# A change to a kernel

A Trainium2 kernel in raw Bass. Each change is traced through the code before it is run; then its result is given, and at the end why.

## The inputs

From the reference program:

~~~python
D_MODEL = 1024
BATCH = 1
SEQ = 256
DEPTH = 1
NORM_EPS = 1e-6
N_BRANCHES = 4
BRANCH_WIDTH = 512
D_FF = 4 * D_MODEL
Q_BLOCK = 128
DN_HEADS = 4
DN_HEAD_DIM = 128
DN_CONV = 4
DN_CHUNK = 64
MLA_HEADS = 4
MLA_Q_RANK = 256
MLA_KV_RANK = 128
MLA_NOPE = 128
MLA_ROPE = 64
MLA_V = 128
MLA_QK_DIM = MLA_NOPE + MLA_ROPE
ROPE_THETA = 10000.0
SG_GROUPS = 4
SG_GROUP_DIM = 128
SG_CHUNK = 128
FOX_HEADS = 4
FOX_HEAD_DIM = 128
IN_SPLITS = (
    3 * DN_HEADS * DN_HEAD_DIM,
    DN_HEADS * DN_HEAD_DIM,
    DN_HEADS,
    DN_HEADS,
    MLA_Q_RANK,
    MLA_KV_RANK,
    MLA_ROPE,
    SG_GROUPS * SG_GROUP_DIM,
    SG_GROUPS * SG_GROUP_DIM,
    3 * FOX_HEADS * FOX_HEAD_DIM,
    FOX_HEADS,
    N_BRANCHES * D_MODEL,
)
D_IN = sum(IN_SPLITS)
DEPTH_2 = 2
PLE_DIM = 256
N_EVEN = (DEPTH_2 + 1) // 2
N_ODD = DEPTH_2 // 2
SSD_HEADS = 16
SSD_HEAD_DIM = 64
SSD_INNER = SSD_HEADS * SSD_HEAD_DIM
SSD_GROUPS = 2
SSD_HPG = SSD_HEADS // SSD_GROUPS
SSD_STATE = 128
def setup_inputs(seed=0):
    out = dict(first_inputs(seed))
    for name, value in second_inputs(seed + 1).items():
        if name != "x":
            out[name + "_2"] = value
    return out
def setup_inputs(seed=0):
    import zlib
    import numpy as np
    out = dict(_drawn_inputs(seed))
    spreads = {}
    factors = {'mla_q_norm_g': 5.233,
     'mla_kv_norm_g': 3.37,
     'mla_qk_q_g': 5.053,
     'mla_qk_k_g': 5.242,
     'fox_q_norm_g': 4.035,
     'fox_k_norm_g': 4.323,
     'ssd_conv_b_2': 8.0,
     'ssd_d_2': 47.886,
     'ssd_norm_w_2': 200.0,
     'b_qkv_2': 8.0,
     'attn_sinks_2': 8.0,
     'b_o_2': 5.099,
     'b_ple_gate_2': 8.0,
     'dn_a_log': 32.6,
     'sg_v_norm_g': 3.476,
     'dn_dt_bias': 8.0,
     'dn_out_norm_g': 3.189}
    for name, (base, spread) in spreads.items():
        noise = np.random.default_rng([zlib.crc32(name.encode()), seed]).standard_normal(out[name].shape)
        drawn = base * np.exp(spread * noise) if base else spread * noise
        out[name] = jnp.asarray(drawn.astype(out[name].dtype))
    for name, factor in factors.items():
        out[name] = (out[name] * factor).astype(out[name].dtype)
    return out
~~~

## The kernel

This version passes the check below. Parts that the changes do not touch are left out, as marked.

~~~python
from contextlib import ExitStack
import numpy as np
import concourse.bass as bass
from concourse import mybir
F32 = mybir.dt.float32
F32R = mybir.dt.float32r
I32 = mybir.dt.int32
ACT = mybir.ActivationFunctionType
ALU = mybir.AluOpType
AX_X = mybir.AxisListType.X
P = 128
TOK = 256
NT = TOK // P
# ... lines 14 to 20 left out
MLA_QR, MLA_KVR, NOPE, ROPE = 256, 128, 128, 64
QK = NOPE + ROPE
# ... lines 23 to 52 left out
def gemm_plan():
    g = []
    for j, n in enumerate(("dq", "dk", "dv")):
# ... lines 56 to 116 left out
        first, k0 = len(units), k0[0] if k0 else 0
# ... lines 118 to 123 left out
TURNS = (("x0", KD), ("x1", KD), ("oa", 4), ("cqkv", 3), ("merged", KD), ("x2", KD), ("x3", KD), ("p0", 2), ("y", KD),
# ... lines 125 to 134 left out
def const_table():
    i = np.arange(P)
    same = (i[:, None] // 64) == (i[None, :] // 64)
    parts = {
        "eps6": np.full((P, 1), 1e-6),
        "eps5": np.full((P, 1), 1e-5),
        "freq": np.broadcast_to(
            (np.float32(10000.0) ** (-np.arange(0, ROPE, 2, dtype=np.float32) / ROPE))[None], (P, ROPE // 2)),
        "ident": np.eye(P),
        "tri64": (i[:, None] <= i[None, :]) & same,
        "blk64": same, "tri": i[:, None] <= i[None, :], "ones": np.ones((P, P)),
        "strict": i[:, None] < i[None, :],
        "causal0": np.where(i[None, :] <= i[:, None], 0.0, NEG),
        "open": np.zeros((P, P)),
        "causal1": np.where(i[None, :] <= i[:, None], 0.0, NEG),
        "prev": np.where(i[None, :] > i[:, None], 0.0, NEG),
        "causal2": np.where(i[None, :] <= i[:, None], 0.0, NEG),
    }
    r, c = i[:, None] % 64, i[None, :64]
    parts["tri64c"] = r <= c
    parts["identc"] = r == c
    for s in range(6):
# ... lines 157 to 159 left out
        parts[f"lvl{s}"] = down if s else up
    at, cols = 0, []
    for n, a in parts.items():
        CONST[n] = (at, a.shape[1])
        at += a.shape[1]
        cols.append(np.asarray(a, np.float32))
    return np.ascontiguousarray(np.concatenate(cols, axis=1))
CONST_ARRAY = const_table()
HEAD_COLS = CONST["ident"][0] + P
ROWS_A = (("norm1_g", 8), ("mla_q_norm_g", 2), ("mla_kv_norm_g", 1), ("fox_q_norm_g", 1), ("fox_k_norm_g", 1),
# ... lines 170 to 179 left out
def build(nc, a, out):
    chunks, units = gemm_plan()
    turns = turn_plan()
# ... lines 183 to 187 left out
    with ctx:
# ... lines 189 to 197 left out
        XThi, XTlo = XT[:, 0], XT[:, 1]
# ... lines 199 to 225 left out
        def acol(name, j=0):
            return colA[:, rows_a[name] + j:rows_a[name] + j + 1]
# ... lines 228 to 238 left out
        BRhi = sb("BRhi", [P, 8, TOK], F32R, m1)
        BRlo = sb("BRlo", [P, 8, TOK], F32R, m1)
# ... lines 241 to 254 left out
        ang_0 = sb("ang_0", [P, NT, ROPE // 2], where=m1)
        ang_t = sb("ang_t", [P, NT, ROPE // 2], where=m1)
# ... lines 257 to 265 left out
        dn = sb("dn", [P, 13, 1024], where=m1a)
# ... lines 267 to 350 left out
        qkv = dn[:, 4:7, :].rearrange("p a (f t) -> p (a f) t", t=TOK)
        XN1 = dn[:, 7:9, :]
        sw = dn[:, 10, 0:W].rearrange("p (g s) -> p g s", g=4)
        qT, kT = dn[:, 4, :], dn[:, 5, :]
        qT4, kT4, vT4 = (dn[:, 4 + i, :].rearrange("p (h t) -> p h t", h=4) for i in range(3))
        d_v = dn[:, 6, :]
        d_e, d_lt, d_at, d_br = (dn[:, i, 0:W] for i in (2, 1, 3, 0))
        d_egr = dn[:, 9, :]
        root_row = dn[:, 9, 0:TOK]
        still = dn[:, 11, 0:W // 2].bitcast(mybir.dt.bfloat16)
        d_kbe, d_kdec, d_vb = dn[:, 7, :], dn[:, 8, :], dn[:, 0, :]
        d_x, d_y, d_t1 = dn[:, 10, 0:W], dn[:, 11, 0:W], dn[:, 12, 0:W]
        d_u, d_w, d_vn, d_s, d_o, d_osq = (
            dn[:, 6, :], dn[:, 12, :], dn[:, 1, :], dn[:, 10, 0:W], dn[:, 5, :], dn[:, 2, :])
        acc = ctx.enter_context(nc.psum_tensor("acc", [P, 2, NT, BANK], F32))
        pm = ctx.enter_context(nc.psum_tensor("pm", [P, 4, BANK], F32))
# ... lines 367 to 370 left out
        names = """p0_in f_rows x_in x1_in id_in r_in c_in k_in w_hi w_lo w_used evac0 evac1 t_pe t_hi t_lo rstd rs_col rs_row rs_sb g_in g_col cols dn_sqh dn_sql
# ... lines 372 to 377 left out
        S = {n: sem(n) for n in names}
# ... lines 379 to 465 left out
        def _(pool):
            nc.gpsimd.memset(still[:], 1.0).then_inc(S["still"], 1)
            for u, (w, k, nk, c0, width) in enumerate(units):
                if u in (begun("fg1_4", 0), begun("fg1_5", 0)):
                    t = int(u == begun("fg1_5", 0))
                    pool.wait_ge(S["t_pe"], turns["x7"][0] + 4)
# ... lines 472 to 477 left out
        def _(act):
            seq = [0]
            def link(ins):
                seq[0] += 1
                ins.then_inc(S["act_seq"], 1)
                act.wait_ge(S["act_seq"], seq[0])
# ... lines 484 to 497 left out
            def ready(name):
                high_halves(landed(name) + AHEAD)
                act.wait_ge(S["w_used"], landed(name))
            def leave(name, out_, func=ACT.Copy):
                ready(name)
                view = accF(name) if chunks[name][5] == "F" else accT(name)
                fn(out_, view, func).then_inc(evac_at(name)[0], 1)
            def turn(name, hi, gain=None, first=0, stop=None):
                g0, n, nf = turns[name]
                for g in range(first, n if stop is None else stop):
                    k = min(2, nf - 2 * g)
                    act.wait_ge(S["t_pe"], g0 + g + 1)
                    bank = pm[:, (g0 + g) % 4, 0:k * TOK].rearrange("p (f t) -> p f t", t=TOK)
                    if gain is None:
                        fn(hi[:, 2 * g:2 * g + k, :], bank, ACT.Copy).then_inc(S["t_hi"], 1)
                    else:
                        for f in range(k):
                            last = fn(hi[:, 2 * g + f, :], bank[:, f, :], ACT.Copy, scale=gain(2 * g + f))
                        last.then_inc(S["t_hi"], 1)
            def turn_half(name, hi, t, h, bias=None):
                g = turns[name][0] + 2 * t + h
# ... lines 519 to 538 left out
            turn("x0", BRhi, lambda f: acol("norm1_g", f), stop=1)
            high_halves(1)
            turn("x0", BRhi, lambda f: acol("norm1_g", f), first=1, stop=2)
# ... lines 542 to 546 left out
            turn("x0", BRhi, lambda f: acol("norm1_g", f), first=2, stop=3)
            high_halves(3)
            turn("x0", BRhi, lambda f: acol("norm1_g", f), first=3)
            high_halves(4)
            turn("x1", XThi, lambda f: acol("norm1_g", f))
# ... lines 552 to 554 left out
            def silu(j):
                act.wait_ge(*evac_at(("dq", "dk", "dv")[j]))
                return fn(qkv[:, 4 * j:4 * j + 4, :], qkv[:, 4 * j:4 * j + 4, :], ACT.Silu)
            high_halves(landed("dk") + AHEAD)
# ... lines 559 to 562 left out
            def squares(j):
                link(silu(j))
                link(fn(d_sq(j), dn[:, 4 + j, :], ACT.Square))
                fn(head_part(BRhi, j), d_sq(j), ACT.Copy).then_inc(S["dn_sqh"], 1)
# ... lines 567 to 570 left out
            ready("abc")
# ... lines 572 to 647 left out
            turn("oa", BRhi[:, branch_tiles(0), :])
            turn("cqkv", MQhi, lambda f: acol("mla_q_norm_g", f) if f < 2 else acol("mla_kv_norm_g"))
            act.wait_ge(S["t_lo"], turns["oa"][0] + turns["oa"][1])
# ... lines 651 to 655 left out
            fn(BRhi[:, branch_tiles(2), :].rearrange("p a b -> p (a b)"),
# ... lines 657 to 664 left out
            for j in range(2):
                ready(f"ukv{j}")
# ... lines 667 to 690 left out
            for i in range(2):
                last = fn(fT[:, 4 * i:4 * i + 4, :].rearrange("p a b -> p (a b)"),
                          pm[:, 2 * i:2 * i + 2, :].rearrange("p a b -> p (a b)"), ACT.Copy,
                          scale=acol(("fox_q_norm_g", "fox_k_norm_g")[i]))
# ... lines 695 to 709 left out
            def outputs1(st):
                act.wait_ge(S["a_o"], st + 1)
                fn(heads_tiles(BRhi, st), pm[:, 2 * (st % 2), :], ACT.Copy).then_inc(S["a_hi"], 1)
# ... lines 713 to 739 left out
            turn("x2", XThi, lambda f: acol("norm2_g", f), stop=2)
            act.wait_ge(*evac_at("wo1"))
            high_halves(landed("wo1") + AHEAD)
            turn("x2", XThi, lambda f: acol("norm2_g", f), first=2)
# ... lines 744 to 822 left out
            act.wait_ge(S["t_lo"], turns["y"][0] + turns["y"][1])
# ... lines 824 to 829 left out
            def centre(t):
                for c in range(2):
                    x = pm[:, (turns["x7"][0] + 2 * t + c) % 4, :]
# ... lines 833 to 899 left out
            def queries(c):
                ready(f"aq{c}")
# ... lines 902 to 907 left out
            ready("ak")
# ... lines 909 to 944 left out
        def _(v):
            seq = [0]
            V = nc.vector
            def link(ins):
                seq[0] += 1
                ins.then_inc(S["dve_seq"], 1)
                v.wait_ge(S["dve_seq"], seq[0])
            def turn(name, hi, lo, gain=None, first=0, stop=None):
                g0, n, nf = turns[name]
                for g in range(first, n if stop is None else stop):
                    k = min(2, nf - 2 * g)
                    v.wait_ge(S["t_hi"], g0 + g + 1)
                    bank = pm[:, (g0 + g) % 4, 0:k * TOK].rearrange("p (f t) -> p f t", t=TOK)
                    if gain is None:
                        V.tensor_tensor(lo[:, 2 * g:2 * g + k, :], bank, hi[:, 2 * g:2 * g + k, :].bitcast(F32),
                                        ALU.subtract).then_inc(S["t_lo"], 1)
                    else:
                        for f in range(k):
                            last = V.scalar_tensor_tensor(
                                out=lo[:, 2 * g + f, :], in0=bank[:, f, :], scalar=gain(2 * g + f),
                                in1=hi[:, 2 * g + f, :].bitcast(F32), op0=ALU.mult, op1=ALU.subtract)
                        last.then_inc(S["t_lo"], 1)
            def turn_half(name, hi, lo, t, h, bias=None):
                g = turns[name][0] + 2 * t + h
                bank = pm[:, g % 4, :].rearrange("p (f t) -> p f t", t=P)
                part = slice(4 * h, 4 * h + 4), slice(t * P, (t + 1) * P)
                if bias is None:
                    v.wait_ge(S["t_hi"], g + 1)
                    last = V.tensor_tensor(lo[:, part[0], part[1]], bank, hi[:, part[0], part[1]].bitcast(F32),
                                           ALU.subtract)
                else:
                    v.wait_ge(S["t_hi"], turns[name][0] + 2 * h + t + 1)
                    for f in range(4):
                        last = V.scalar_tensor_tensor(out=lo[:, 4 * h + f, part[1]], in0=bank[:, f, :],
                                                      scalar=bias(4 * h + f),
                                                      in1=hi[:, 4 * h + f, part[1]].bitcast(F32),
                                                      op0=ALU.add, op1=ALU.subtract)
                last.then_inc(S["t_lo"], 1)
            def scratch(bank, n, at=0):
                return pm[:, bank, at:at + n]
            def variance(out_, sums, n, eps):
                return V.tensor_scalar(out_, sums, 1.0 / n, eps, ALU.mult, ALU.add)
            def refine(out_, r, x, y):
                link(V.tensor_tensor(y, x, r, ALU.mult))
                link(V.scalar_tensor_tensor(out=y, in0=y, scalar=-0.5, in1=r, op0=ALU.mult, op1=ALU.mult))
                return V.scalar_tensor_tensor(out=out_, in0=y, scalar=1.5, in1=r, op0=ALU.add, op1=ALU.mult)
            def half_variance(first, n, sums, count, eps, sign=1.0):
                return V.tensor_scalar(rv[:, first:first + n], sums, -0.5 * sign / count, -0.5 * sign * eps, ALU.mult, ALU.add)
            def refine_columns(first, n, sign=1.0):
                cols = [slice(c, c + 1) for c in range(first, first + n)]
                for c in cols:
                    last = V.tensor_scalar(rw[:, c], rv[:, c], rs[:, c], rs[:, c], ALU.mult, ALU.mult)
                link(last)
                for c in cols:
                    last = V.tensor_scalar(rs[:, c], rw[:, c], 1.5 * sign, rs[:, c], ALU.add, ALU.mult)
                link(last)
            def softplus_tail(x, y, n, bank, first=64, step=64):
                at = [bank[:, first + step * i:first + step * i + NT * n].rearrange("p (t h) -> p t h", t=NT) for i in range(3)]
                z, p, o = at[0:3]
                zs_, z2 = (b[:, :, 0:n] for b in (sp_z, sp_z2))
                link(V.tensor_scalar(z, y, 2.0, None, ALU.add))
                link(V.reciprocal(z, z))
                V.tensor_tensor(zs_, z, y, ALU.mult)
                link(V.tensor_tensor(p, z, y, ALU.mult))
                link(V.tensor_tensor(z2, p, zs_, ALU.mult))
                link(V.tensor_scalar(p, z2, 1.0 / 17, 1.0 / 15, ALU.mult, ALU.add))
                link(V.tensor_tensor(p, p, z2, ALU.mult))
                for k in (13, 11, 9, 7, 5, 3):
                    link(V.scalar_tensor_tensor(out=p, in0=p, scalar=1.0 / k, in1=z2, op0=ALU.add, op1=ALU.mult))
                V.tensor_scalar(sp[:, :, 0:n], x, 0.0, None, ALU.max)
                link(V.scalar_tensor_tensor(out=p, in0=p, scalar=1.0, in1=zs_, op0=ALU.add, op1=ALU.mult))
                link(V.scalar_tensor_tensor(out=o, in0=p, scalar=2.0, in1=sp[:, :, 0:n], op0=ALU.mult, op1=ALU.add))
                return o
            def heads_of(col, n=P):
                return col.rearrange("p t h -> p h t").unsqueeze(3).to_broadcast([P, 4, NT, n])
            def ht(ap):
                return ap.rearrange("p (h t s) -> p h t s", h=4, t=NT)
            v.wait_ge(S["g_col"], 1)
            V.tensor_copy(colA[:, 0:KD], acc[:, 0, 0, 0:KD]).then_inc(S["g_col"], 1)
            v.wait_ge(S["g_col"], 2)
            turn("x0", BRhi, BRlo, lambda f: acol("norm1_g", f), stop=2)
            v.wait_ge(S["rstd"], 1)
# ... lines 1027 to 1037 stand in the diff
            turn("x1", XThi, XTlo, lambda f: acol("norm1_g", f))
            v.wait_ge(S["p0_in"], 16)
            link(V.tensor_copy(posf[:], posi[:]))
            ang = pm[:, 0, 0:2 * NT * 32].rearrange("p (i t d) -> p i t d", i=2, t=NT)
            freq_pos = pm[:, 0, 2 * NT * 32:3 * NT * 32].rearrange("p (t d) -> p t d", t=NT)
            for t in range(NT):
                last = V.tensor_scalar(freq_pos[:, t], con("freq"), posf[:, t:t + 1], None, ALU.mult)
# ... lines 1045 to 1064 stand in the diff
            V.tensor_copy(colA[:, KD:n_a], pm[:, 1, KD:n_a])
            V.tensor_copy(colB[:], pm[:, 1, P:P + n_b]).then_inc(S["cols"], 1)
            v.wait_ge(S["cols"], 2)
            for j, name in enumerate(("dq", "dk", "dv")):
                v.wait_ge(S["w_used"], landed(name))
                if j == 0:
                    link(V.tensor_tensor(accF(name), accF(name), root_row.unsqueeze(1).to_broadcast([P, 4, TOK]), ALU.mult))
                elif j == 1:
                    v.wait_ge(S["s_wt"], 1)
                    V.tensor_tensor(swT[:], pm[:, 3, :].rearrange("p (g t) -> p g t", g=4),
                                    con("tri").unsqueeze(1).to_broadcast([P, 4, P]), ALU.mult)
                for back in range(4):
                    for f in range(4 * j, 4 * j + 4):
                        w, x = acol("dn_conv_w", 12 * (3 - back) + f), accF(name)[:, f % 4, 0:TOK - back]
                        if back == 0:
                            last = V.tensor_scalar(qkv[:, f, :], x, w, None, ALU.mult)
                        else:
                            last = V.scalar_tensor_tensor(out=qkv[:, f, back:], in0=x, scalar=w,
                                                          in1=qkv[:, f, back:], op0=ALU.mult, op1=ALU.add)
                    if back < 3:
                        link(last)
                last.then_inc(evac_at(name)[0], 1)
                if j > 0:
                    v.wait_ge(S["dn_sqh"], j)
                    V.tensor_tensor(head_part(BRlo, j - 1), d_sq(j - 1), head_part(BRhi, j - 1).bitcast(F32),
                                    ALU.subtract).then_inc(S["dn_sql"], 1)
            v.wait_ge(S["w_used"], landed("abc"))
            v.wait_ge(S["c_in"], 48)
            ga, gf = accT("abc")[:, :, 0:4], accT("abc")[:, :, ABC:ABC + 4]
            V.tensor_tensor(ga, ga, headv("dn_dt_bias").unsqueeze(1).to_broadcast([P, NT, 4]), ALU.add)
            link(V.scalar_tensor_tensor(out=gf, in0=gf, scalar=-1.0,
                                        in1=headv("fox_f_bias").unsqueeze(1).to_broadcast([P, NT, 4]),
                                        op0=ALU.mult, op1=ALU.subtract))
            for i, g in enumerate((ga, gf)):
                last = V.tensor_copy(logit[:, :, 4 * i:4 * i + 4], g)
            link(last)
            for i, g in enumerate((ga, gf)):
                last = V.scalar_tensor_tensor(out=sp_y[:, :, 4 * i:4 * i + 4], in0=g, scalar=-1.0,
                                              in1=logit[:, :, 4 * i:4 * i + 4], op0=ALU.mult, op1=ALU.max)
            last.then_inc(S["sp_in"], 1)
            v.wait_ge(S["sp_e"], 1)
            free = acc[:, chunks["abc"][0] % 2, 0, ABC + DN_H + 4:BANK]
            softplus = softplus_tail(logit[:, :, 0:8], sp_y[:, :, 0:8], 8, free, 0, 16)
            V.tensor_copy(nlf[:], softplus[:, :, 4:8])
            link(V.scalar_tensor_tensor(out=dng[:], in0=softplus[:, :, 0:4], scalar=-1.0,
                                        in1=ea[:].unsqueeze(1).to_broadcast([P, NT, 4]), op0=ALU.mult, op1=ALU.mult))
            plus = free[:, 0:NT * 4].rearrange("p (t h) -> p t h", t=NT)
            link(V.tensor_scalar(plus, beta[:], 1.0, None, ALU.add))
            V.reciprocal(beta[:], plus).then_inc(S["dn_g"], 1)
            v.wait_ge(S["dn_rn"], 1)
            V.scalar_tensor_tensor(out=qT, in0=pm[:, 0:2, :].rearrange("p a b -> p (a b)"), scalar=DH ** -0.5,
                                   in1=qT, op0=ALU.mult, op1=ALU.mult)
            V.tensor_tensor(kT, pm[:, 2:4, :].rearrange("p a b -> p (a b)"), kT, ALU.mult).then_inc(S["dn_qkn"], 1)
            v.wait_ge(S["dn_qkn"], 1)
            v.wait_ge(S["dn_gc"], 1)
            sums = pm[:, 0, 0:16].rearrange("p (k h) -> p k h", h=4)
            V.tensor_copy(ncs[:], pm[:, 0, 16:24].rearrange("p (t h) -> p t h", t=NT))
            link(V.tensor_copy(gcs[:, 0:2, :], sums[:, 0:2, :]))
            V.tensor_tensor(gcs[:, 2:4, :], sums[:, 2:4, :], gcs[:, 0:2, :], ALU.subtract).then_inc(S["dn_gcs"], 1)
            v.wait_ge(S["dn_rows"], 1)
# ... lines 1125 to 1142 left out
            V.tensor_tensor(by_tile(d_at), by_tile(pm[:, 1, :]), con("tri64c").unsqueeze(1).to_broadcast([P, 8, 64]),
                            ALU.mult).then_inc(S["dn_lt"], 1)
            v.wait_ge(S["dn_lt"], 2)
            V.tensor_tensor(by_tile(d_t1), by_tile(d_lt), con("lvl0").unsqueeze(1).to_broadcast([P, 8, 64]), ALU.mult)\
                .then_inc(S["dn_ml"], 1)
            v.wait_ge(S["dn_ml"], 1)
            V.tensor_tensor(by_tile(d_y), con("identc").unsqueeze(1).to_broadcast([P, 8, 64]), by_tile(d_t1),
# ... lines 1150 to 1171 left out
            for s in range(1, 6):
                v.wait_ge(S["dn_t1"], s)
                V.tensor_tensor(by_tile(d_t1).rearrange("p (a k) s -> p a k s", a=2),
                                pm[:, 0::2, 0:TOK].rearrange("p a (k s) -> p a k s", s=64),
                                con(f"lvl{s}").unsqueeze(1).unsqueeze(1).to_broadcast([P, 2, 4, 64]), ALU.mult)\
# ... lines 1177 to 1189 left out
            V.tensor_tensor(zs[:].rearrange("p t (k s) -> p t k s", s=P),
                            zs[:].rearrange("p t (k s) -> p t k s", s=P),
                            o_g[:].unsqueeze(1).unsqueeze(1).to_broadcast([P, NT, 4, P]), ALU.mult)
# ... lines 1193 to 1197 left out
            for n in range(4):
# ... lines 1199 to 1211 left out
                if n == 0:
                    V.tensor_copy(d_s, pm[:, 3, :]).then_inc(S["sc_s"], 1)
                    v.wait_ge(S["f_rn"], 1)
                    V.tensor_tensor(fx[:, :, 0:D].rearrange("p t (k d) -> p t k d", d=DH),
                                    fx[:, :, 0:D].rearrange("p t (k d) -> p t k d", d=DH),
                                    rs1[:, 0:16].rearrange("p (t k) -> p t k", t=NT).unsqueeze(3)
                                    .to_broadcast([P, NT, 8, DH]), ALU.mult).then_inc(S["f_xn"], 1)
                elif n < 3:
# ... lines 1220 to 1229 left out
                    else:
                        v.wait_ge(S["s_rn"], 1)
                        v8 = sgv[:].rearrange("p t (k d) -> p (t k) d", d=P)
                        V.tensor_tensor(v8, v8, rs1[:, 16:24].unsqueeze(2).to_broadcast([P, 8, P]), ALU.mult)\
# ... lines 1234 to 1242 left out
            link(V.tensor_tensor(o_acc, o_acc, rs[:, 0:8].unsqueeze(2).to_broadcast([P, 8, P]), ALU.mult))
# ... lines 1244 to 1247 left out
            turn("oa", BRhi[:, branch_tiles(0), :], BRlo[:, branch_tiles(0), :])
            turn("cqkv", MQhi, MQlo, lambda f: acol("mla_q_norm_g", f) if f < 2 else acol("mla_kv_norm_g"))
            V.tensor_copy(mq[:, 1, :, :, NOPE:QK],
                          abc[:, :, 8 + 3 * P:ABC].unsqueeze(2).to_broadcast([P, NT, 4, ROPE]))\
# ... lines 1252 to 1264 left out
            for g in range(4):
                half = pm[:, g // 2, (g % 2) * TOK:(g % 2 + 1) * TOK].rearrange("p (n t) -> p n t", n=NT)
                last = V.scalar_tensor_tensor(out=half, in0=half, scalar=acol("sg_v_norm_g", g),
                                              in1=s_b[:, g * P:(g + 1) * P].unsqueeze(1).to_broadcast([P, NT, P]),
# ... lines 1269 to 1281 left out
            V.tensor_tensor(BRlo[:, branch_tiles(2), :].rearrange("p a b -> p (a b)"), spatial,
                            BRhi[:, branch_tiles(2), :].rearrange("p a b -> p (a b)").bitcast(F32),
# ... lines 1284 to 1288 left out
            for i in range(2):
# ... lines 1290 to 1304 left out
                link(V.tensor_tensor(n8, q8, r8.unsqueeze(2).to_broadcast([P, 8, QK]), ALU.mult))
                g8 = m_g[:, i, :].unsqueeze(1).to_broadcast([P, 8, QK])
# ... lines 1307 to 1309 left out
                x1, x2 = n24[:, :, :, NOPE:NOPE + 32], n24[:, :, :, NOPE + 32:QK]
                cos = cs[:, 0].unsqueeze(2).to_broadcast([P, NT, 4, 32])
                sin = cs[:, 1].unsqueeze(2).to_broadcast([P, NT, 4, 32])
                V.tensor_tensor(ro[:, 0], x1, cos, ALU.mult)
                V.tensor_tensor(rt[:, 1], x2, sin, ALU.mult)
                V.tensor_tensor(ro[:, 1], x2, cos, ALU.mult)
                link(V.tensor_tensor(rt[:, 3], x1, sin, ALU.mult))
# ... lines 1317 to 1320 left out
            causal = span("causal0", "causal1").unsqueeze(1).to_broadcast([P, 2, 3 * P])
# ... lines 1322 to 1328 left out
            def weighted1(st):
# ... lines 1330 to 1332 left out
                V.tensor_tensor(pS[:, st % 2, :, 0:P], sc[:, :, 0:P], inv[:, :, 0:1].to_broadcast([P, 2, P]), ALU.mult)
                V.tensor_tensor(pS[:, st % 2, :, P:3 * P], sc[:, :, P:3 * P],
                                inv[:, :, 1:2].to_broadcast([P, 2, 2 * P]), ALU.mult).then_inc(S["a_p"], 1)
            def output_low1(st):
                v.wait_ge(S["a_hi"], st + 1)
                V.tensor_tensor(heads_tiles(BRlo, st), pm[:, 2 * (st % 2), :], heads_tiles(BRhi, st).bitcast(F32),
# ... lines 1339 to 1364 left out
            turn("x2", XThi, XTlo, lambda f: acol("norm2_g", f), stop=2)
            added("wo1", 1)
            turn("x2", XThi, XTlo, lambda f: acol("norm2_g", f), first=2)
# ... lines 1368 to 1392 left out
            def per_head(col):
                return col.unsqueeze(col.ndim).to_broadcast(list(col.shape) + [SSD_D])
            def by_head(ap):
                return ap.rearrange("p (h d) -> p h d", d=SSD_D)
            for j in range(3):
# ... lines 1398 to 1409 left out
                if j == 1:
# ... lines 1411 to 1413 left out
                    link(V.tensor_tensor(gd, gd, headv("ssd_dt_bias").unsqueeze(1).to_broadcast([P, NT, SSD_H]),
# ... lines 1415 to 1427 left out
                    V.scalar_tensor_tensor(out=da[:], in0=softplus, scalar=-1.0,
                                           in1=ea2[:].unsqueeze(1).to_broadcast([P, NT, SSD_H]),
# ... lines 1430 to 1435 left out
            V.tensor_tensor(cbm[:], pm[:, 2, :].rearrange("p (k s) -> p k s", s=P),
                            con("tri").unsqueeze(1).to_broadcast([P, 4, P]), ALU.mult)
# ... lines 1438 to 1485 left out
            def products(hb):
# ... lines 1487 to 1489 left out
                V.scalar_tensor_tensor(out=em[:, hb % 4], in0=pm[:, row_bank(hb), :].rearrange("p (r s) -> p r s", s=P),
                                       scalar=1.0, in1=cbm[:, hb // 2, :].unsqueeze(1).to_broadcast([P, 4, P]),
# ... lines 1492 to 1524 left out
            def staged(turned, t, c):
                return pm[:, (turns[turned][0] + 2 * t + c) % 4, :]
# ... lines 1527 to 1589 left out
            def feed_forward(i):
# ... lines 1591 to 1613 left out
                def gate(part, c):
# ... lines 1615 to 1617 left out
                    V.tensor_tensor(gate, gate, lnr[:, 4, cols].unsqueeze(1).to_broadcast([P, NT, W]), ALU.add)\
# ... lines 1619 to 1651 left out
            wmask = span("causal1", "causal2").unsqueeze(1).to_broadcast([P, 2, 3 * P])
            def masked(st):
                sc, neg = scores_sinks(st), attn_neg2[:, st % 2, 0:2]
                v.wait_ge(S["a_sc"], st + 5)
                V.tensor_copy(sc[:, :, 0:3 * P + 2:3 * P + 1],
                              headv("attn_sinks")[:, 2 * st:2 * st + 2].unsqueeze(2).to_broadcast([P, 2, 2]))
# ... lines 1658 to 1662 left out
            def weighted(st):
# ... lines 1664 to 1666 left out
                V.tensor_tensor(wS2[:, st % 2, :, 0:P], sc[:, :, 1:P + 1], inv[:, :, 0:1].to_broadcast([P, 2, P]),
                                ALU.mult)
                V.tensor_tensor(wS2[:, st % 2, :, P:3 * P], sc[:, :, P + 1:3 * P + 1],
                                inv[:, :, 1:2].to_broadcast([P, 2, 2 * P]), ALU.mult).then_inc(S["a_p"], 1)
# ... lines 1671 to 1680 left out
            V.tensor_tensor(av[:], accT("av"), bv[:].unsqueeze(1).to_broadcast([P, NT, AKV * AD]), ALU.add)\
# ... lines 1682 to 1737 left out
        def _(pe):
            T = nc.tensor
            def turn(name, src, first=0, stop=None):
                g0, n, nf = turns[name]
                for g in range(first, n if stop is None else stop):
                    if g0 + g >= 4:
                        pe.wait_ge(S["t_lo"], g0 + g - 3)
                    for f in range(min(2, nf - 2 * g)):
                        for t in range(NT):
                            k = 2 * g + f
                            last = T.transpose(pm[:, (g0 + g) % 4, f * TOK + t * P:f * TOK + (t + 1) * P],
                                               src[:, t, k * P:(k + 1) * P], ident)
                    last.then_inc(S["t_pe"], 1)
            def turn_half(name, n, t, h):
                g = turns[name][0] + 2 * t + h
# ... lines 1753 to 1760 left out
            def turned(name):
                return lambda j: (S["t_lo"], turns[name][0] + j + 1)
# ... lines 1763 to 1778 left out
            def tiles_apart(name, hi, lo, half, between={}, apart=APART, ready=None):
# ... lines 1780 to 1782 left out
                for t in range(NT):
                    for u in range(end - apart, end):
                        if (t, u - end + apart) in between:
                            between[t, u - end + apart]()
                        if ready is not None:
                            pe.wait_ge(*ready(t, u - first))
# ... lines 1789 to 1795 left out
            def units_B(name, us, ready):
                n, first, _, kt, width, _, _ = chunks[name]
                for u in us:
                    pe.wait_ge(S["w_hi"], u + 1)
                    for i in range(units[u][2]):
                        k = 2 * UK * (u - first) + i
                        if ready is not None and i % UK == 0:
                            pe.wait_ge(*ready(k // UK))
# ... lines 1804 to 1816 left out
            def product(name, hi, lo, start=0, stop=None, ready=None, used=1):
                n, first, end, kt, width, mode, left = chunks[name]
                begins, ends = name not in CONTINUED, name not in PARTIAL
                if start == 0:
                    enter(name)
                us = range(first + start, end if stop is None else first + stop)
                if mode == "B":
                    last = units_B(name, us, ready)
                    if used:
                        last.then_inc(S["w_used"], used)
                    return
                for u in us:
                    pe.wait_ge(S["w_lo"], u + 1)
                    for i in range(units[u][2]):
                        k = STEP[mode] * (u - first) + i
                        if ready is not None and i % UK == 0:
                            pe.wait_ge(*ready(k // UK))
                        wh, wl = piece(whi, u)[:, i, :], piece(wlo, u)[:, i, :]
                        done, opens = ends and k == kt - 1, begins and k == 0
                        if mode == "T":
                            for t in range(NT):
                                tok = slice(t * P, (t + 1) * P)
                                o = acc[:, n % 2, t, 0:width]
                                T.matmul(o, hi[:, k, tok], wh, start=opens, stop=False)
                                T.matmul(o, hi[:, k, tok], wl, start=False, stop=False)
                                last = T.matmul(o, lo[:, k, tok], wh, start=False, stop=done)
                        else:
                            for f in range(width // P):
                                o = acc[:, n % 2, f // 2, (f % 2) * TOK:(f % 2 + 1) * TOK]
                                fs = slice(f * P, (f + 1) * P)
                                T.matmul(o, wh[:, fs], hi[:, k, :], start=opens and f % 2 == 0, stop=False,
                                         skip_group_check=True)
                                T.matmul(o, wh[:, fs], lo[:, k, :], start=False, stop=False, skip_group_check=True)
                                last = T.matmul(o, wl[:, fs], hi[:, k, :], start=False, stop=done,
                                                skip_group_check=True)
                    if used:
                        last.then_inc(S["w_used"], used)
            def mm(o, lhs, rhs, start=True, stop=True, **k):
                return T.matmul(o, lhs, rhs, start=start, stop=stop, **k)
            def flat(i, n=P):
                return pm[:, i // BANK, i % BANK:i % BANK + n]
            def row_of(o, col):
                return T.transpose(o, col.to_broadcast([P, P]), ident)
            def keep_busy(count):
                for _ in range(count):
                    T.matmul(acc[:, 1, 0, :], still[:, 0:P], still[:], start=True, stop=True)
            pe.wait_ge(S["still"], 1)
            keep_busy(11)
            pe.wait_ge(S["id_in"], 16)
            for t in range(NT):
                pe.wait_ge(S[("x_in", "x1_in")[t]], 16)
                for k in range(KD):
                    last = T.transpose(pm[:, k // 2, (k % 2) * TOK + t * P:(k % 2) * TOK + (t + 1) * P],
                                       X[:, t, k * P:(k + 1) * P], ident)
                    if t and k % 2:
                        last.then_inc(S["t_pe"], 1)
                if t == 0:
                    pe.wait_ge(S["g_in"], 16)
                    T.transpose(acc[:, 0, 0, 0:KD], rowsA[0:KD, :], ident[0:KD, 0:KD]).then_inc(S["g_col"], 1)
            keep_busy(4)
            n_dq, first_dq = chunks["dq"][0:2]
            def raw_part(w, x, j, starts=False, stops=False):
                for i in range(UK):
                    k = UK * j + i
                    for f in range(4):
                        last = T.matmul(acc[:, n_dq % 2, f // 2, (f % 2) * TOK:(f % 2 + 1) * TOK],
                                        piece(w, first_dq + j)[:, i, f * P:(f + 1) * P], x[:, k, :],
                                        start=starts and i == 0 and f % 2 == 0, stop=stops and i == UK - 1, skip_group_check=True)
                return last
            def high_part(j):
                pe.wait_ge(S["w_hi"], first_dq + j + 1)
                pe.wait_ge(S["t_hi"], turns["x0"][0] + j + 1)
                raw_part(whi, BRhi, j, starts=j == 0)
                pe.wait_ge(S["t_lo"], turns["x0"][0] + j + 1)
                raw_part(whi, BRlo, j)
            def low_part(j):
                pe.wait_ge(S["w_lo"], first_dq + j + 1)
                raw_part(wlo, BRhi, j, stops=j == 3).then_inc(S["w_used"], 1)
            pe.wait_ge(S["g_col"], 2)
            high_part(0)
            high_part(1)
            low_part(0)
            pe.wait_ge(S["rs_col"], 1)
            for t in range(NT):
                last = row_of(acc[:, 1, 0, t * P:(t + 1) * P], rs[:, t:t + 1])
            last.then_inc(S["rs_row"], 1)
            high_part(2)
            low_part(1)
# ... lines 1905 to 1917 stand in the diff
            last.then_inc(S["s_wt"], 1)
            product("dk", XThi, XTlo, 3)
            for name in ("dv", "abc"):
                product(name, XThi, XTlo)
            def from_x(name, start=0, stop=None):
                product(name, XThi, XTlo, start, stop)
            pe.wait_ge(S["dn_sql"], 2)
            for i in range(4):
                tiles = slice(2 * i, 2 * i + 2)
                mm(pm[:, i, :], onesR[:], BRhi[:, tiles, :].rearrange("p f t -> p (f t)"), stop=False)
                last = mm(pm[:, i, :], onesR[:], BRlo[:, tiles, :].rearrange("p f t -> p (f t)"), start=False)
            last.then_inc(S["dn_l2"], 1)
            from_x("z")
            pe.wait_ge(S["dn_qkn"], 1)
            pe.wait_ge(S["dn_g"], 1)
            both = [ap.rearrange("p t h -> p (t h)") for ap in (dng[:], nlf[:])]
            mm(pm[:, 0, 0:8], con("tri64"), both[0])
            mm(pm[:, 0, 8:16], con("blk64"), both[0])
            mm(pm[:, 0, 16:24], con("tri"), both[1])
            mm(pm[:, 0, 20:24], ones, nlf[:, 0, :], start=False, skip_group_check=True).then_inc(S["dn_gc"], 1)
            from_x("fq", 0, 2)
            pe.wait_ge(S["dn_gcs"], 1)
            for h in range(4):
                for t in range(NT):
                    i = (h * NT + t) * P
                    row_of(flat(i), gcs[:, t, h:h + 1])
                    last = row_of(flat(2 * BANK + i), beta[:, t, h:h + 1])
            last.then_inc(S["dn_rows"], 1)
            from_x("fq", 2, 4)
            from_x("fk", 0, 1)
            pe.wait_ge(S["dn_qkn"], 1)
            pe.wait_ge(S["dn_e0"], 1)
            pe.wait_ge(S["dn_egr"], 1)
            for h in range(4):
                for t in range(NT):
                    i = (h * NT + t) * P
                    for j in range(2):
                        at, cols = i // 2, slice(i + 64 * j, i + 64 * j + 64)
                        mm(pm[diag(j), 0, at:at + 64], kT[:, cols], kT[:, cols])
                        last = mm(pm[diag(j), 1, at:at + 64], kT[:, cols], qT[:, cols])
            last.then_inc(S["dn_kk"], 1)
            from_x("fk", 1, 3)
            pe.wait_ge(S["dn_lt"], 2)
            for i in range(0, 1024, P):
                T.transpose(flat(i), kT[:, i:i + P], ident)
                last = T.transpose(flat(2 * BANK + i), d_v[:, i:i + P], ident)
            last.then_inc(S["dn_kv"], 1)
            from_x("fk", 3, 4)
            from_x("fv", 0, 1)
            from_x("fv", 1, 2)
            def half(name, hi, lo, u, i, used=1):
                n, first, _, kt, width, mode, _ = chunks[name]
                if u == 0 and i == 0:
                    enter(name)
                if i == 0:
                    pe.wait_ge(S["w_lo"], first + u + 1)
                at, k = (first + u) % SPLIT, UK * u + i
                wh, wl = whi[:, at, i, 0:width], wlo[:, at, i, 0:width]
                if mode == "F":
# ... lines 1977 to 2074 left out
            def from_branch(name, start=0, stop=None, ready=None):
                tiles = branch_tiles(int(name[2]))
                product(name, BRhi[:, tiles], BRlo[:, tiles], start, stop, ready=ready)
# ... lines 2078 to 2130 left out
            from_branch("br0_0", ready=turned("oa"))
# ... lines 2132 to 2208 left out
            product("wo0", XThi, XTlo, 0, 1, ready=turned("merged"))
            pe.wait_ge(*evac_at("br3_1"))
            turn("merged", merged, first=2)
            product("wo0", XThi, XTlo, 1, ready=turned("merged"))
# ... lines 2213 to 2216 left out
            product("f1_0", XThi, XTlo, 0, 1, ready=turned("x2"))
            pe.wait_ge(*evac_at("wo1"))
            turn("x2", X, first=2)
            product("f1_1", XThi, XTlo, 0, 1, ready=turned("x2"), used=0)
            product("f1_0", XThi, XTlo, 1, ready=turned("x2"), used=2)
            product("f1_1", XThi, XTlo, 1, ready=turned("x2"))
            for c in range(2, DFF // HW):
                product(f"f1_{c}", XThi, XTlo)
            product("f2_0", FFhi, FFlo, ready=lambda j: (S["f1_lo"], j + 1))
# ... lines 2226 to 2230 left out
            product("xbc0", XThi, XTlo, 0, 1, ready=turned("x3"))
            pe.wait_ge(*evac_at("f2_1"))
            turn("x3", X, first=2)
            product("xbc0", XThi, XTlo, 1, ready=turned("x3"))
# ... lines 2235 to 2310 left out
            def from_short(name, start=0, stop=None):
                product(name, BYhi[:, KD:], BYlo[:, KD:], start, stop, ready=lambda j: (S["c_lo"], j // 2 + 1))
# ... lines 2313 to 2317 left out
            product("mo0b", BYhi[:, 0:KD], BYlo[:, 0:KD], ready=turned("y"))
            tiles_apart("mo1b", BYhi[:, 0:KD], BYlo[:, 0:KD], True)
            def feed_forward(i):
# ... lines 2321 to 2328 left out
                for c in range(n):
                    product(f"fg{i}_{c}", XThi, XTlo, ready=None if c else lambda j: turned(a_turn)(1 + 2 * (j // 2)))
                    product(f"fu{i}_{c}", XThi, XTlo)
                product(f"fd{i}_0", Hhi, Hlo, ready=lambda j: (S["h_lo"], n * i + j + 1))
# ... lines 2333 to 2341 left out
                tiles_apart(f"pg{i}_0", XThi, XTlo, False,
                            {(1, 0): second_tile, (1, 1): lambda: turn_half(b_turn, 2 * i + 1, 1, 1)},
                            ready=lambda t, j: turned(b_turn)(2 * t + j // 2))
# ... lines 2345 to 2350 left out
            product("aq0a", XThi[:, 0:4], XTlo[:, 0:4], ready=turned("x6"))
# ... lines 2352 to 2355 left out
            product("aq0", XThi[:, 4:8], XTlo[:, 4:8], ready=lambda j: turned("x6")(2 + j))
# ... lines 2357 to 2512 left out
def kernel(**inputs):
    import concourse.bacc as bacc
    from concourse.bass_utils import run_bass_kernel_spmd
    def flat(name, *shape):
        return np.ascontiguousarray(inputs[name]).reshape(shape)
    arrays = {"x": flat("x", TOK, D), "consts": CONST_ARRAY, "w_in": flat("w_in", D, -1)}
    arrays["positions"] = np.ascontiguousarray(flat("positions", NT, P).T)
    for name in ("mla_w_uq", "mla_w_ukv", "w_out", "w_ff1", "w_ff2"):
        arrays[name] = np.ascontiguousarray(inputs[name])[0]
    for i in range(4):
        arrays[f"w_branch{i}"] = np.ascontiguousarray(inputs["w_branch"])[0, i]
    for i in range(2):
        for name, old in (("w_gate", "w_ffn_gate_2"), ("w_up", "w_ffn_up_2"), ("w_down", "w_ffn_down_2"),
                          ("w_ple", "w_ple_2"), ("w_pgate", "w_ple_gate_2")):
            arrays[f"{name}{i}"] = np.ascontiguousarray(inputs[old])[i]
        arrays[f"p{i}"] = np.ascontiguousarray(inputs["p_2"])[i, 0]
    for name, old in (("w_in_mix", "w_in_mix_2"), ("w_out_mix", "w_out_mix_2"), ("w_qkv", "w_qkv_2"),
                      ("w_o", "w_o_2")):
        arrays[name] = np.ascontiguousarray(inputs[old])[0]
    qk_bias = np.ascontiguousarray(flat("b_qkv_2", -1)[0:10 * P]).reshape(10, P)
    arrays["rows_a"] = np.concatenate([flat(name, -1, P) for name, _ in ROWS_A])
    own_rows = {"b_qk": qk_bias, "ln_mix_b": np.ascontiguousarray(inputs["ln_mix_b_2"])[1].reshape(KD, P)}
    arrays["rows_b"] = np.concatenate([own_rows[name] if name in own_rows else flat(name + "_2", -1, P)
                                       for name, _ in ROWS_B])
    arrays["heads"] = np.concatenate([flat(name if name[0] in "df" else name + "_2", -1) for name, _ in HEADS])
    arrays["b_v"] = np.ascontiguousarray(flat("b_qkv_2", -1)[10 * P:])
    for name in ("dn_out_norm_g", "mla_qk_q_g", "mla_qk_k_g", "sg_b_s"):
        arrays[name] = flat(name, -1)
    arrays["sg_w_s"] = np.ascontiguousarray(inputs["sg_w_s"])[0]
    arrays["b_o"] = flat("b_o_2", -1)
    for i in range(2):
        for name in ("ln_mix_g", "ln_mix_b", "ln_ffn_g", "ln_ffn_b", "b_ple_gate"):
            arrays[f"{name}{i}"] = np.ascontiguousarray(inputs[name + "_2"])[i]
# ... lines 2546 to 2552 left out
~~~

## The check

Each version is built for the chip and then run in the instruction-level simulator with its race detector on. The run must end, and the outputs must be finite and agree with the reference within bounds. A version can fail by a data race, a semaphore race, a deadlock, NaN or inf, wrong values, a read of memory that it has not written, or a refusal by the build. The simulator fills memory that was never written with NaN and refuses most reads of bytes that still belong to an earlier tile. The race detector takes semaphore waits and drains, with what follows from them, as order. Queue order serves between TensorE's matmuls and transposes, except in the row-tile case below; on another engine it does not order a compute instruction's write after an earlier compute instruction's read, whatever the distance. It also counts as data races, when nothing orders them, two engines on one PSUM bank and 32-partition quadrant, reads included; two matmuls from different row tiles of one tiling mode into one bank and quadrant; and two Pool instructions in which different Q7 cores both read or both write the same 16 partitions, the cores being counted from each operand's start partition. A wait on an engine's compute instruction covers its earlier compute instructions. Most reads of SBUF or PSUM bytes last written under another tensor's name are refused, padding included.

## Change 1, to the kernel above

~~~diff
--- before.py
+++ after.py
@@ -1027,11 +1027,14 @@
             link(half_variance(0, NT, ss[:, 0:NT], D, 1e-6))
             refine_columns(0, NT)
             V.engine_nop().then_inc(S["rs_col"], 1)
-            turn("x0", BRhi, BRlo, lambda f: acol("norm1_g", f), first=2)
+            turn("x0", BRhi, BRlo, lambda f: acol("norm1_g", f), first=2, stop=3)
             v.wait_ge(S["rs_row"], 1)
             V.tensor_copy(root_row, acc[:, 1, 0, 0:TOK]).then_inc(S["rs_sb"], 1)
             v.wait_ge(S["rs_sb"], 1)
             for g in range(turns["x1"][0], turns["x1"][0] + turns["x1"][1]):
+                if g % 4 == 3:
+                    turn("x0", BRhi, BRlo, lambda f: acol("norm1_g", f), first=3)
+                    v.wait_ge(S["t_lo"], turns["x0"][0] + 4)
                 bank = pm[:, g % 4, :].rearrange("p (f t) -> p f t", t=TOK)
                 V.tensor_tensor(bank, bank, root_row.unsqueeze(1).to_broadcast([P, 2, TOK]), ALU.mult)\
                     .then_inc(S["t_pe"], 1)
@@ -1045,20 +1048,20 @@
             link(last)
             link(V.tensor_copy(ang_0[:], freq_pos))
             big = 1.5 * 2 ** 23
+            both = pm[:, 0, 0:2 * NT * 32].rearrange("p (i d) -> p i d", i=2)
+            plain = ang_0[:].rearrange("p t d -> p (t d)")
             for i, turn_at in ((0, 0.25), (1, 0.0)):
-                link(V.tensor_scalar(ang[:, i], ang_0[:], 1.0 / (2 * np.pi), turn_at, ALU.mult, ALU.add))
-                link(V.tensor_scalar(ang[:, i], ang[:, i], big, None, ALU.add))
-                link(V.tensor_scalar(ang[:, i], ang[:, i], -big, None, ALU.add))
-                parts = (6.28125, 0.00193500518798828125, 2 * np.pi - 6.28125 - 0.00193500518798828125)
-                tmp = ang_t[:]
-                link(V.scalar_tensor_tensor(out=tmp, in0=ang[:, i], scalar=-parts[0], in1=ang_0[:],
-                                            op0=ALU.mult, op1=ALU.add))
-                link(V.scalar_tensor_tensor(out=tmp, in0=ang[:, i], scalar=-parts[1], in1=tmp,
-                                            op0=ALU.mult, op1=ALU.add))
-                link(V.scalar_tensor_tensor(out=ang[:, i], in0=ang[:, i], scalar=-parts[2], in1=tmp,
-                                            op0=ALU.mult, op1=ALU.add))
-                if i == 0:
-                    link(V.tensor_scalar(ang[:, 0], ang[:, 0], np.pi / 2, None, ALU.add))
+                last = V.tensor_scalar(both[:, i], plain, 1.0 / (2 * np.pi), turn_at, ALU.mult, ALU.add)
+            link(last)
+            link(V.tensor_scalar(both, both, big, None, ALU.add))
+            link(V.tensor_scalar(both, both, -big, None, ALU.add))
+            parts = (6.28125, 0.00193500518798828125, 2 * np.pi - 6.28125 - 0.00193500518798828125)
+            rest = dn[:, 12, 0:2 * NT * 32].rearrange("p (i d) -> p i d", i=2)
+            link(V.scalar_tensor_tensor(out=rest, in0=both, scalar=-parts[0],
+                                        in1=plain.unsqueeze(1).to_broadcast([P, 2, NT * 32]), op0=ALU.mult, op1=ALU.add))
+            link(V.scalar_tensor_tensor(out=rest, in0=both, scalar=-parts[1], in1=rest, op0=ALU.mult, op1=ALU.add))
+            link(V.scalar_tensor_tensor(out=both, in0=both, scalar=-parts[2], in1=rest, op0=ALU.mult, op1=ALU.add))
+            link(V.tensor_scalar(both[:, 0], both[:, 0], np.pi / 2, None, ALU.add))
             lim = 3.1415925
             V.tensor_scalar(ang[:, 0:2], ang[:, 0:2], lim, -lim, ALU.min, ALU.max).then_inc(S["m_ang"], 1)
             v.wait_ge(S["cols"], 1)
@@ -1905,13 +1908,14 @@
             high_part(3)
             low_part(2)
             low_part(3)
-            pe.wait_ge(*turned("x1")(3))
+            pe.wait_ge(*turned("x1")(1))
             pe.wait_ge(S["k_in"], 16)
             pe.wait_ge(S["r_in"], 32)
             T.transpose(pm[:, 1, 0:n_a], rowsA[0:n_a, :], ident[0:n_a, 0:n_a])
             T.transpose(pm[:, 1, P:P + n_b], rowsB[0:n_b, :], ident[0:n_b, 0:n_b]).then_inc(S["cols"], 1)
             pe.wait_ge(S["rs_sb"], 1)
-            product("dk", XThi, XTlo, 0, 3)
+            product("dk", XThi, XTlo, 0, 3, ready=turned("x1"))
+            pe.wait_ge(*turned("x1")(3))
             pe.wait_ge(S["s_w"], 16)
             for g in range(4):
                 last = T.transpose(pm[:, 3, g * P:(g + 1) * P], sw[:, g, :], ident)
~~~

### Trace

1. Hunks, in order.
 - Vector, first hunk: `turn("x0", ..., first=2)` becomes `first=2, stop=3`. The group-3 turn moves into the x1 loop under `if g % 4 == 3`, followed by a wait on `t_lo` at 4. It touches pm bank 3, BRlo tiles 6 and 7, `t_hi`, `t_lo`, and the timing of `t_pe`.
 - Vector, second hunk: the two angle reductions are merged. New views are `both` (pm bank 0, columns 0:128), `plain` (ang_0) and `rest` (dn row 12, columns 0:128). The use of `ang_t` goes.
 - TensorE: the wait before the rowsA and rowsB transposes drops from `turned("x1")(3)` to `(1)`. `product("dk", ..., 0, 3)` gains `ready=turned("x1")`. The wait `(3)` moves behind it, ahead of the pm bank 3 transposes.

2. Group numbers. x0 has 8 tiles, so groups 0..3. x1 has groups 4..7, in banks 0..3. On Vector, the turns of groups 0 and 1 bring `t_lo` to 2, and the group-2 turn brings it to 3. The loop then runs g=4 (bank 0), g=5 (bank 1), g=6 (bank 2). At g=7 the x0 group-3 turn waits `t_hi` 4 and raises `t_lo` to 4, and then bank 3 is scaled. The inner `g` belongs to the function, so the outer `g` stays 7, and `bank` is formed after the call.

3. Does the in-place product overwrite a bank still being read?
 - Banks 0 and 1: Vector's reads come before the `link` calls of `half_variance` and `refine_columns`, which cover earlier Vector instructions.
 - Bank 2: its read comes before the root_row copy, and `v.wait_ge(S["rs_sb"], 1)` covers it.
 - Bank 3: its read is the new turn, closed by `v.wait_ge(S["t_lo"], turns["x0"][0] + 4)`.
 - ScalarE reads banks 0..2 before `t_hi` 1..3, each awaited by the matching turn. Its bank 3 read ends with `t_hi` 4, awaited at g=7. While ScalarE may still read bank 3, Vector is on banks 0..2, so no bank is shared.

4. `t_pe` has two producers, TensorE for 1..4 and Vector for 5..8. Could Vector's increment at g=4 now satisfy ScalarE's wait for 4 early? The wait on `t_hi` 4 no longer precedes it. However, `v.wait_ge(S["rs_row"], 1)` does, and `rs_row` is raised by a TensorE transpose issued after all the x0 transposes. A wait on an engine's compute instruction covers its earlier compute instructions, so the first four increments are in before the fifth. ScalarE's wait for 4 is met by TensorE's fourth, and its wait for 5 only by Vector's. At g=7 the eighth increment makes 8.

5. Can the later `t_lo` 4 close a cycle? TensorE's `high_part(3)` waits for `t_lo` 4. Vector needs `rs_row` and `t_hi` 4 to get there. `rs_row` is raised before `high_part(2)`, after `low_part(0)` and `rs_col`. `rs_col` is raised by Vector before its x0 group-2 turn. ScalarE's x0 group 3 needs `t_pe` 4, already raised, plus `high_halves(3)` before x1 work. The printed lines of that path need nothing behind `high_part(3)`. The body of `high_halves` is left out, but its arguments and its place in ScalarE's order are unchanged. No cycle is visible.

6. root_row: it is copied from acc[:, 1, 0] before the loop, and `rs_sb` is awaited on Vector before its first read. TensorE still has `pe.wait_ge(S["rs_sb"], 1)` before dk writes into acc. Deferring x0 group 3 changes neither: dq is multiplied by root_row only after `w_used` reaches landed dq, which needs `high_part(3)` and `low_part(3)`.

7. Bank 1 transposes. `turned("x1")(1)` is `t_lo` at 4+1+1 = 6. Who still uses bank 1 then? ScalarE's read for group 5 ended before `t_hi` 6, and Vector's own read ended with `t_lo` 6, which was gated by `t_hi` 6. Vector's in-place write of bank 1 came earlier still. Remaining x1 work is in banks 2 and 3, and the angle work is in bank 0. The next printed access is `V.tensor_copy(colA[:, KD:n_a], pm[:, 1, KD:n_a])`, behind `v.wait_ge(S["cols"], 1)`. The Trainium skill's PSUM page guards by bank and quadrant, and here no second engine shares bank 1. ScalarE may read colA 0:KD during x1, but the later colA copy starts at KD.

8. dk with early readiness. `high_part` and `raw_part` show two k per unit for four parts, so UK is 2 and dk's units 0, 1, 2 start at k = 0, 2, 4. `ready(k // UK)` then waits `t_lo` 5, 6, 7. Those cover XTlo tiles 0:2, 2:4 and 4:6, and XThi of the same tiles, since each `t_lo` follows its `t_hi`. ScalarE and Vector may meanwhile write tiles 6 and 7, which dk reads in unit 3 only. `product("dk", XThi, XTlo, 3)` has no `ready`; is it covered? Yes: `pe.wait_ge(*turned("x1")(3))`, `t_lo` 8, now stands between them.

9. Bank 3 transposes of `sw` overwrite group 7's bank. The same `t_lo` 8 wait stands before them, so both readers are done. Vector's swT read remains behind `s_wt`.

10. Angle layout. `ang` is (i t d) with 2, 2, 32, so `ang[:, i]` starts at 64i. `both[:, i]` is 64 columns from 64i: the same bytes. freq_pos is at 128:192, untouched by `both`. `plain` is ang_0 flattened, contiguous [P, 64], written by the linked copy. Vector's group-4 read of bank 0 lies before `link(V.tensor_copy(posf...))`, so rewriting bank 0 is ordered.

11. Arithmetic and ordering. The two first instructions write disjoint halves, and the link on the second covers both. The big add, big subtract and three reductions are each linked, on [P, 2, 64]. The broadcast of `plain` matches that shape. Each two-input instruction has one PSUM input (`both`) and one SBUF input (`plain` or `rest`), within the skill's limit of one PSUM tensor input for VectorE. All operands start at partition 0 and are fp32. Half 0 had pi/2 added before half 1 began; the halves are independent and now get the same operations. Only half 0 gets pi/2, linked before the clamp. Values are unchanged.

12. `rest` in dn row 12. Who else owns it? The printed views of row 12 are `d_t1` and `d_w`, used in the later delta-rule stage. `sw` is row 10, `still` row 11, root_row row 9, XN1 rows 7 and 8, qkv rows 4..6. `rest` is written as dn before its first read, so no foreign name is read. The `d_sq` definition is left out, but ScalarE's `squares(0)` begins with `silu(0)`, which waits for dq's evacuation, issued by Vector after the angle block and its links. An unseen early use of row 12 cannot be excluded; none is printed.

13. Weighing. Mixed producers on `t_pe`, early reuse of bank 1, and early dk reads were the serious questions. The riskiest new access is the bank 3 product at g=7, closed by the new wait on `t_lo` 4. The early transposes close on `t_lo` 6, and dk's last unit on the moved wait for 8. The residual risk is hidden use of dn row 12. The forecast is a pass.

Verdict before the run: it passes the check (chance of passing: 90 in 100).

### Result

The version passed the check. It also gave the right result on a Trainium2 chip.

## Why change 1 passed

A near version failed with a data race:

~~~text
PsumBankConflict: PSUM bank conflict (core 0): PE WRITE(pm) and the earlier DVE READ(pm) both use PSUM bank 7, partitions 0-31, and nothing orders them: the earlier instruction is DVE instruction #28 and engine PE is only synchronized with DVE instructions through #26.
[cut]
~~~

From that version to this one:

~~~diff
--- before.py
+++ after.py
@@ -1916,4 +1916,5 @@
             pe.wait_ge(S["rs_sb"], 1)
             product("dk", XThi, XTlo, 0, 3, ready=turned("x1"))
+            pe.wait_ge(*turned("x1")(3))
             pe.wait_ge(S["s_w"], 16)
             for g in range(4):
~~~

The easiest place to break is the early release of TensorE. `product("dk", XThi, XTlo, 0, 3, ready=turned("x1"))` waits only for `t_lo` 5, 6 and 7, yet the next TensorE work writes `pm[:, 3, ...]`, the bank of x1's group 7. `pe.wait_ge(*turned("x1")(3))` waits for `t_lo` 8, raised after Vector's last subtraction from that bank. It also covers tiles 6 and 7 of XThi and XTlo, which `product("dk", XThi, XTlo, 3)` reads without a `ready`.

The near version lacks only this line. Its message names a PE write of pm in PSUM bank 7 against DVE read #28, with PE synchronized through #26. acc fills four banks, so pm's bank 3 is likely bank 7. A turn issues two Vector instructions per group, so #26 is likely the end of group 6 and #28 the end of group 7; the PE write is likely a transpose of `sw`. The deciding rule, that two engines on one PSUM bank and quadrant must be ordered, comes from the check and the Trainium skill's PSUM page.

On Vector, the in-place product on bank 3 is kept behind the deferred x0 read by `v.wait_ge(S["t_lo"], turns["x0"][0] + 4)`.

The trace in hindsight. The forecast was right. Steps 8 and 9 decided it: `t_lo` 7 is all that dk's three units wait for, and `t_lo` 8 must stand before unit 3 and the bank 3 transposes. The near version's message confirms step 9; its effect on unit 3's operands was not run separately. Step 5 rested on the unseen body of `high_halves`, step 8 inferred UK from `raw_part`, and step 12 left hidden use of dn row 12 open, since `d_sq` is not printed. The pass settles these doubts for the checker: no deadlock and no reported race on that row. The right result on the chip agrees, without proving that every ordering is safe.

To carry over. When one wait for a whole turn is split into per-unit waits over only part of a product, check that the full wait still stands before the next write to the turn's last PSUM bank and before the remaining units that carry no `ready`.
